# A change to a kernel

A Trainium2 kernel in raw Bass for eight cores. Each change is traced through the code before it is run; then its result is given, and at the end why.

## The inputs

From the reference program:

~~~python
D_MODEL = 4096
BATCH = 4
SEQ = 4096
DEPTH = 1
MEM_LEN = 256
MIX_WIDTH = D_MODEL
GROUP_DIM = 128
CONV_WIDTH = MIX_WIDTH // 2
SCONV_WIDTH = MIX_WIDTH - CONV_WIDTH
N_CONV_GROUPS = CONV_WIDTH // GROUP_DIM
N_SCONV_HEADS = SCONV_WIDTH // GROUP_DIM
IN_WIDTH = 2 * CONV_WIDTH + 3 * SCONV_WIDTH
CONV_KERNEL = 31
SHORT_KERNEL = 3
FFN_KERNEL = 3
D_FF = ((8 * D_MODEL // 3 + 255) // 256) * 256
N_XATTN_HEADS = 4
XATTN_HEAD_DIM = D_MODEL // N_XATTN_HEADS
EPS = 1e-6
kernel_name = "hybrid_conformer_shortconv_xattn_convffn"
def setup_inputs(seed: int = 0) -> dict:
    key = jax.random.key(seed)
    ks = jax.random.split(key, 24)
    def nrm(k, shape, scale):
        return jax.random.normal(k, shape, jnp.float32) * scale
    def gain(k, shape):
        return 1.0 + 0.02 * jax.random.normal(k, shape, jnp.float32)
    L = DEPTH
    return {
        "x": nrm(ks[0], (BATCH, SEQ, D_MODEL), 1.0),
        "mem": nrm(ks[1], (BATCH, MEM_LEN, D_MODEL), 1.0),
        "g_mix": gain(ks[2], (L, D_MODEL)),
        "w_in": nrm(ks[3], (L, D_MODEL, IN_WIDTH), D_MODEL ** -0.5),
        "conv_a_w": nrm(ks[4], (L, CONV_KERNEL, CONV_WIDTH), CONV_KERNEL ** -0.5),
        "conv_a_b": nrm(ks[5], (L, CONV_WIDTH), 0.02),
        "ln_a_g": gain(ks[6], (L, CONV_WIDTH)),
        "ln_a_b": nrm(ks[7], (L, CONV_WIDTH), 0.02),
        "conv_b_w": nrm(ks[8], (L, SHORT_KERNEL, SCONV_WIDTH), SHORT_KERNEL ** -0.5),
        "w_out": nrm(ks[9], (L, MIX_WIDTH, D_MODEL), MIX_WIDTH ** -0.5),
        "g_xattn": gain(ks[10], (L, D_MODEL)),
        "g_mem": gain(ks[11], (D_MODEL,)),
        "w_q": nrm(ks[12], (L, D_MODEL, D_MODEL), D_MODEL ** -0.5),
        "w_k": nrm(ks[13], (L, D_MODEL, D_MODEL), D_MODEL ** -0.5),
        "w_v": nrm(ks[14], (L, D_MODEL, D_MODEL), D_MODEL ** -0.5),
        "w_o": nrm(ks[15], (L, D_MODEL, D_MODEL), D_MODEL ** -0.5),
        "g_ffn": gain(ks[16], (L, D_MODEL)),
        "w_gate": nrm(ks[17], (L, D_MODEL, D_FF), D_MODEL ** -0.5),
        "w_up": nrm(ks[18], (L, D_MODEL, D_FF), D_MODEL ** -0.5),
        "conv_f_w": nrm(ks[19], (L, FFN_KERNEL, D_FF), FFN_KERNEL ** -0.5),
        "w_down": nrm(ks[20], (L, D_FF, D_MODEL), D_FF ** -0.5),
        "g_final": gain(ks[21], (D_MODEL,)),
    }
~~~

## The kernel

This version passes the check below. Parts that the changes do not touch are left out, as marked.

~~~python
import numpy as np
from collections import deque
from contextlib import ExitStack
import concourse.bass as bass
import concourse.mybir as mybir
from concourse.bass_utils import run_bass_kernel_spmd
F32 = mybir.dt.float32
BF16 = mybir.dt.bfloat16
ALU = mybir.AluOpType
AF = mybir.ActivationFunctionType
AX = mybir.AxisListType
D = 4096
SEQ = 4096
TOK_CORE = 2048
HALO = 32
HT = 1024
MEM = 256
INW = 10240
DFF = 11008
FC = 86
EPS = 1e-6
NW = 6
AW = 1058
NSLOT = 130
DP = [(0, 16), (16, 16), (32, 12), (44, 16), (60, 16), (76, 10)]
P_GMIX, P_GX, P_GF, P_GFIN, P_GMEM = 0, 32, 64, 96, 128
# ... lines 27 to 30 left out
P_CBW = P_LNB + 16
P_CFW = P_CBW + 48
P_MASK = P_CFW + FC * 3
P_EPS = P_MASK + 1
NPAR = P_EPS + 1
class T:
    __slots__ = ("name", "w", "r", "dsem", "dcount")
    def __init__(self, name):
        self.name = name
        self.w = None
        self.r = {}
        self.dsem = None
        self.dcount = 0
# ... lines 44 to 49 left out
class Prog:
# ... lines 51 to 72 left out
    def op(self, en, fn, reads=(), writes=()):
# ... lines 74 to 76 left out
        ev = (en, eng.count)
        eng.ops.append(("op", fn, waits, None))
# ... lines 79 to 85 left out
    def dma(self, en, out, in_, semT, reads=(), writes=()):
        eng = self.engs[en]
        waits = self._deps(eng, reads, writes)
        if semT.dsem is None:
            semT.dsem = "d%d" % len(self.dsems)
            self.dsems.append(semT.dsem)
        semT.dcount += 1
        ev = (semT.dsem, 16 * semT.dcount)
        def fn(e):
            i = e.dma_start(out=out, in_=in_)
            return i, i
        eng.ops.append(("dma", fn, waits, semT.dsem))
# ... lines 98 to 104 left out
    def wait_all(self, en, tiles):
        eng = self.engs[en]
        waits = self._deps(eng, [], tiles)
        eng.ops.append(("wait", None, waits, None))
    def emit(self, nc, es):
        sems = {}
        for n in list(self.engs) + self.dsems:
# ... lines 112 to 115 left out
        def make(en):
            eng = self.engs[en]
            def body(e):
                for kind, fn, waits, sig in eng.ops:
# ... lines 120 to 123 left out
                    if kind == "dma" or len(waits) == 0:
# ... lines 125 to 127 left out
                    else:
# ... lines 129 to 131 left out
                        first._wait_ge(sems[waits[0][0]], waits[0][1])
# ... lines 133 to 140 left out
class BG:
# ... lines 142 to 145 left out
    def run(self, budget):
        while self.q and budget > 0:
            cost, fn = self.q.popleft()
            fn()
            budget -= cost
    def drain(self):
        self.run(1e9)
def build():
    nc = bass.Bass("TRN2", target_bir_lowering=False)
# ... lines 155 to 161 stand in the diff
    w_out = din("w_out", [32, 128, 4096])
    w_qt = din("w_q", [4, 16, 128, 2048])
    w_k = din("w_k", [32, 128, 4096])
    w_v = din("w_v", [32, 128, 4096])
    w_o = din("w_o", [4, 16, 128, 2048])
    w_gate = din("w_gate", [FC, 128, 4096])
    w_up = din("w_up", [FC, 128, 4096])
    w_down = din("w_down", [32, 128, FC * 128])
# ... lines 170 to 197 stand in the diff
    cbhist = sb("cbhist", [128, 16, 2], F32)
    ghist = sb("ghist", [128, FC, 2], F32)
    misc = sb("misc", [128, 2 * HT + 4], BF16)
    arena = sb("arena", [128, 4, AW], F32)
    yc = sb("yc", [128, HT + 2], F32)
    a3f = sb("a3f", [128, 2304], BF16)
    sm = sb("sm", [128, 36], F32)
    ps = es.enter_context(nc.psum_tensor("ps", [128, 8, 512], F32))
    RT = [[T("R%d_%d" % (i, c)) for c in range(32)] for i in range(2)]
    RgT = [[T("Rg%d_%d" % (i, c)) for c in range(8)] for i in range(2)]
    wT = [T("w%d" % i) for i in range(NW)]
    parT, constT = T("par"), T("const")
    stT = [T("st0"), T("st1")]
    hstT = [T("hst0"), T("hst1")]
    uhT = [T("uh%d" % j) for j in range(16)]
    cbhT = [T("cbh%d" % j) for j in range(16)]
    ghT = [T("gh%d" % j) for j in range(FC)]
    kvoT = [T("kvo0"), T("kvo1")]
    arT = [T("ar%d" % i) for i in range(4)]
    ycT = T("yc")
    sqT, mixoT = T("sq"), T("mixo")
    smT = T("sm")
    bkT = [T("bk%d" % i) for i in range(8)]
# ... lines 221 to 230 stand in the diff
    sq_ = a3f[:, 0:1056]
    mixo = a3f[:, 1152:2208]
    psf = ps[:, :, :].rearrange("p a b -> p (a b)")
    IN = [(3, 352, 0), (2, 512, 0)]
    ST = [(3, 342, 30), (2, 512, 0)]
# ... lines 236 to 241 stand in the diff
            return [3 * i, 3 * i + 1, 3 * i + 2]
        i = nxt("acc1", 3)
        return [2 * i, 2 * i + 1]
    def av(bk, nb, n):
        return ps[:, bk[0]:bk[0] + nb, 0:n]
    def bT(bk):
        return [bkT[b] for b in bk]
    def v(ap, nb):
        return ap.rearrange("p (b n) -> p b n", b=nb)
    def pc(col):
        return par[:, col:col + 1]
    cnt = {"w": 0, "acc0": 0, "acc1": 0, "kv": 0, "ring": 0, "aux": 0, "tb": 0}
    def nxt(key, n):
        i = cnt.get(key, 0) % n
        cnt[key] = i + 1
        return i
    def act(out, in_, func, reads, writes, **kw):
        def fn(e):
            i = e.activation(out=out, in_=in_, func=func, **kw)
            return i, i
        pg.op("act", fn, reads=reads, writes=writes)
    def tt(out, in0, in1, op, reads, writes):
        def fn(e):
            i = e.tensor_tensor(out=out, in0=in0, in1=in1, op=op)
            return i, i
        pg.op("dve", fn, reads=reads, writes=writes)
    def stt(out, in0, scalar, in1, op0, op1, reads, writes):
        def fn(e):
            i = e.scalar_tensor_tensor(out=out, in0=in0, scalar=scalar, in1=in1, op0=op0, op1=op1)
            return i, i
        pg.op("dve", fn, reads=reads, writes=writes)
    def ts(out, in0, s1, s2, op0, op1, reads, writes):
        def fn(e):
            if s2 is None:
                i = e.tensor_scalar(out=out, in0=in0, scalar1=s1, scalar2=None, op0=op0)
            else:
                i = e.tensor_scalar(out=out, in0=in0, scalar1=s1, scalar2=s2, op0=op0, op1=op1)
            return i, i
        pg.op("dve", fn, reads=reads, writes=writes)
    def recip(out, in_, reads, writes):
        def fn(e):
            i = e.reciprocal(out=out, in_=in_)
            return i, i
        pg.op("dve", fn, reads=reads, writes=writes)
    def mms(lst, reads, writes):
        def fn(e):
            first = last = None
            for (out, lhsT, rhs, s, t) in lst:
                last = e.matmul(out, lhsT=lhsT, rhs=rhs, start=s, stop=t)
                if first is None:
                    first = last
            return first, last
        pg.op("pe", fn, reads=reads, writes=writes)
    def trs(lst, reads, writes):
        def fn(e):
            first = last = None
            for (out, in_, idn) in lst:
                last = e.transpose(out, in_, idn)
                if first is None:
                    first = last
            return first, last
        pg.op("pe", fn, reads=reads, writes=writes)
    def wload(src, n):
# ... lines 305 to 313 stand in the diff
            lst = []
# ... lines 315 to 321 stand in the diff
        return bk
    ring_lists = {}
    busy = set()
    def ring(name):
        lst = ring_lists[name]
        for _ in lst:
            rec = lst[nxt("ring_" + name, len(lst))]
            if rec[2].name not in busy:
                busy.add(rec[2].name)
                return rec
        raise RuntimeError("no free buffer")
    def free(rec):
        busy.discard(rec[2].name)
    e_hst = [(hst[i][:, :], [hstT[i]], hstT[i]) for i in range(2)]
    e_ar = [(arena[:, i, 0:HT + 2], [arT[i]], arT[i]) for i in range(4)]
    e_yc = (yc[:, :], [ycT], ycT)
# ... lines 338 to 357 stand in the diff
        xs = [R[1][:, c, 0:2 * n].bitcast(F32) for c in range(32)]
        for b in range(3):
            for g in range(8):
                pg.dma("sp", R[1][:, 4 * g:4 * g + 4, 0:2 * n].bitcast(F32),
                       xin[4 * g:4 * g + 4, :, b * n:(b + 1) * n].rearrange("c p t -> p c t"),
                       RgT[1][g], writes=RT[1][4 * g:4 * g + 4])
            sqs = [(sq_[:, 0:n], sqT), (mixo[:, 0:n], mixoT)]
# ... lines 365 to 393 stand in the diff
    def kv_unit(wd, dstD, dscr, e_):
        bk, bkt = aux_bank()
# ... lines 396 to 408 stand in the diff
    KT = hst[0][:, 0:HT].bitcast(BF16)
# ... lines 410 to 428 stand in the diff
              wsl[si][:, ec * 256:(ec + 1) * 256], ec == 0, ec == 7) for mc in range(2) for ec in range(8)],
# ... lines 430 to 440 stand in the diff
        bufs = {}
        def load(c):
            rec = ring("in")
            pg.dma("sp", rec[0][:, 0:HT], xin[c][:, HALO + HT:HALO + 2 * HT], rec[2], writes=rec[1])
            bufs[c] = rec
# ... lines 446 to 462 left out
    def norm_items(bg, H, gcol, r, srcs, rname, lead=1):
        bufs = {}
        n, base = NST[H], ST[H][2]
        def load(c):
            rec = ring(rname)
            src, dT = srcs(c)
            pg.dma("sp", rec[0][:, 0:n], src, rec[2], reads=dT, writes=rec[1])
            bufs[c] = rec
        def item(c):
# ... lines 472 to 476 left out
            rec = bufs.pop(c)
            free(rec)
            buf, bT_, _ = rec
            stt(R[r][:, c, base:base + n], buf[:, 0:n], pc(gcol + c), st[H][:, :], ALU.mult, ALU.mult,
# ... lines 481 to 488 stand in the diff
            m = min(4, nk - 4 * g)
            def fn(g=g, m=m):
                pg.dma("sp", R[r][:, 4 * g:4 * g + m, rbase:rbase + n],
                       scr[k0 + 4 * g:k0 + 4 * g + m, :, c0:c0 + n].rearrange("c p t -> p c t"),
                       RgT[r][g], reads=dT[H][k0 + 4 * g:k0 + 4 * g + m], writes=RT[r][4 * g:4 * g + m])
            out.append(fn)
        return out
    fT = [T("f%d" % i) for i in range(NSLOT)]
    fsem = [T("fsem%d" % i) for i in range(24)]
    def inherit(dst, srcs):
        for t in srcs:
            evs = list(t.r.items()) + ([t.w] if t.w is not None else [])
            for sk, val in evs:
                if dst.r.get(sk, 0) < val:
                    dst.r[sk] = val
    def f_loads(b, k0, k1):
        out = []
        k = k0
        while k < k1:
            s0 = (86 * b + k) % NSLOT
            m = min(8, k1 - k, NSLOT - s0)
            def fn(k=k, s0=s0, m=m):
                pg.dma("sp", RR[:, s0 * 512:(s0 + m) * 512], f_scr[b][:, k * 512:(k + m) * 512],
                       fsem[nxt("fsem", 24)], reads=fD[b // 2][k:k + m], writes=fT[s0:s0 + m])
# ... lines 513 to 516 left out
        nb, n, _ = ST[H]
        o = 0 if H == 0 else 2
        bk = acc(H)
# ... lines 520 to 523 left out
        nb, n, _ = ST[H]
# ... lines 525 to 529 left out
        nb, n, _ = ST[H]
        w = nb * n
        bk = acc(H)
        pv = av(bk, nb, n)
        mms([(ps[:, bk[b], 0:n], onesB[:, :], sq_[:, b * n:(b + 1) * n], True, True)
             for b in range(nb)], [sqT, constT], bT(bk))
        act(pv, pv, AF.Ln, [parT], bT(bk), bias=pc(P_EPS))
        act(pv, pv, AF.Exp, [], bT(bk), scale=-0.5)
# ... lines 538 to 552 left out
    def mix_stage(H, slot_hook):
        cq = BG()
        geo = IN[H]
        nb, n, _ = geo
# ... lines 557 to 560 left out
        for j in range(17):
# ... lines 562 to 594 left out
            cq.drain()
# ... lines 596 to 605 left out
            if j >= 1:
                ln_a2(j - 1, H, bl)
            if full:
# ... lines 609 to 763 stand in the diff
    dnbT = []
    for nm, buf, par_t in (("h0", hst[0][:, 0:HT], hstT[0]), ("h1", hst[1][:, 0:HT], hstT[1]),
                           ("mi", misc[:, 0:2 * HT].bitcast(F32), kvoT[0])):
# ... lines 767 to 775 left out
    for i in range(10):
        t = T("kq%d" % i)
        src = yc[:, (i - 8) * 512:(i - 7) * 512] if i >= 8 else arena[:, i // 2, (i % 2) * 512:(i % 2 + 1) * 512]
        keepb.append((src, [t], t))
# ... lines 780 to 786 stand in the diff
        def load(oc):
            rec = ring("dn")
            pg.dma("sp", rec[0], h_scr[oc][:, hb:hb + 512], rec[2], reads=(hD[b // 2][oc],), writes=rec[1])
            bufs[oc] = rec
        def mm(oc, pcs):
# ... lines 792 to 794 left out
            for (k0, m) in pcs:
# ... lines 796 to 803 left out
                mms(lst, [wT[si]] + rd, [bkT[bk]])
        def fini(oc):
            bk = banks[oc]
# ... lines 807 to 813 stand in the diff
        for fn in f_loads(b, 66 if b == 0 else 44, FC):
            fn()
        for oc in range(NF):
            mm(oc, DP[:cut])
        nl = f_loads(b + 1, 0, 44) if b < 3 else []
        for oc in range(32):
            mm(oc, DP[cut:] if oc < NF else DP)
            fini(oc)
            if nl and oc >= NF and oc % 3 == 0:
                nl.pop(0)()
# ... lines 824 to 830 stand in the diff
            return
        for c in range(32):
            buf, bT_, _ = keepb[c]
            stt(buf, buf, pc(P_GFIN + c), stv, ALU.mult, ALU.mult, [svT, parT], bT_)
# ... lines 835 to 841 stand in the diff
            free(rc)
            o = rc[0]
            stt(o, o, pc(P_GFIN + cc), st[b % 2][:, 0:512], ALU.mult, ALU.mult, [stT[b % 2], parT], rc[1])
            pg.dma("sp", out_d[cc][:, b * 512:(b + 1) * 512], o, rc[2], reads=rc[1], writes=(outT[cc],))
        def item(c):
            rec = ring("dn")
# ... lines 848 to 856 left out
    bg0, bgs, bgn = BG(), BG(), BG()
# ... lines 858 to 861 left out
    def hook0(s):
        if s < 8:
            bg0.run(7.0)
        elif s < 50:
            bg0.drain()
# ... lines 867 to 871 left out
        else:
            while kvs:
                kv_unit(*kvs.pop(0))
            bgs.drain()
            bgn.run(3.0 if s % 5 == 4 else 1.3)
    mix_stage(0, hook0)
    bgn.drain()
# ... lines 879 to 884 stand in the diff
            if gvw:
                f, h, i = gvw.pop(0)
                f(h, i)
        if s >= 40 and s % 4 == 0 and ld:
            ld.pop(0)()
    mix_stage(1, hook1)
    while gvw:
        f, h, i = gvw.pop(0)
# ... lines 893 to 934 stand in the diff
        inherit(keepb[22 + i][2], [ycT if i >= 8 else arT[i // 2]])
    bgf = BG()
    for b in range(4):
        dn_stage(b, bgf)
    pg.wait_all("sp", hstT + [ycT] + kvoT + arT + RT[0] + outT + hD[1] + hD[0] + [t for t, _ in dnbT])
# ... lines 940 to 968 left out
def make_in_maps(inp, ncores=8):
    x = np.asarray(inp["x"], np.float32)
    mem = np.asarray(inp["mem"], np.float32)
# ... lines 972 to 980 left out
    pars = [pack_params(small, 0), pack_params(small, 1)]
    maps = []
    for c in range(ncores):
        b, half = c // 2, c % 2
        t0 = half * TOK_CORE
        xi = np.zeros((D, HALO + TOK_CORE), np.float32)
        if half == 0:
            xi[:, HALO:] = x[b, 0:TOK_CORE].T
# ... lines 989 to 995 stand in the diff
def kernel(**inputs):
    key = "full"
# ... lines 998 to 1004 left out
        b, half = c // 2, c % 2
        out[b, half * TOK_CORE:(half + 1) * TOK_CORE] = res.results[c]["out"].reshape(D, TOK_CORE).T
    return out
~~~

## The check

Each version is built for the chip and then run in the instruction-level simulator with its race detector on. The run must end, and the outputs must be finite and agree with the reference within bounds. A version can fail by a data race, a semaphore race, a deadlock, NaN or inf, wrong values, a read of memory that it has not written, or a refusal by the build. The simulator fills memory that was never written with NaN and refuses most reads of bytes that still belong to an earlier tile.

## Change 1, to the kernel above

~~~diff
--- before.py
+++ after.py
@@ -155,7 +155,7 @@
     def din(name, shp):
         return nc.dram_tensor(name, shp, F32, kind="ExternalInput").ap()
     xin = din("xin", [32, 128, HALO + TOK_CORE])
-    memin = din("memin", [32, 128, MEM])
+    memin = din("memin", [16, 128, 2 * MEM])
     par_d = din("params", [128, NPAR])
     id_d = din("ident", [128, 128])
     w_in = din("w_in", [80, 128, 4096])
@@ -170,28 +170,28 @@
     out_d = nc.dram_tensor("out", [32, 128, TOK_CORE], F32, kind="ExternalOutput").ap()
     def scrd(name, shp, dt):
         return nc.dram_tensor(name, shp, dt, kind="Internal").ap()
-    h_scr = scrd("h_scr", [32, 128, 2 + TOK_CORE], F32)
+    h_scr = scrd("h_scr", [32, 128, 64 + TOK_CORE], F32)
+    hx_scr = scrd("hx_scr", [32, 128, HT], BF16)
     mix_scr = scrd("mix_scr", [32, 128, 2 + TOK_CORE], BF16)
     f_scr = scrd("f_scr", [4, 128, FC * 512], BF16)
     kt_scr = scrd("kt_scr", [4, 128, 8 * MEM], BF16)
     vt_scr = scrd("vt_scr", [4, 128, 8 * MEM], BF16)
     g_scr = scrd("g_scr", [2, 128, 64 * MEM], BF16)
-    vw_scr = scrd("vw_scr", [16, 128, 8 * 256], BF16)
+    vw_scr = scrd("vw_scr", [32, 128, 8 * 128], BF16)
     pg = Prog()
     es = ExitStack()
     es.enter_context(nc.allow_low_precision("bf16 matmul operands with fp32 PSUM accumulation"))
     def sb(name, shape, dt):
         return es.enter_context(nc.sbuf_tensor(name, shape, dt))
     NR0 = 32 * (HALO + HT)
-    RR = sb("RR", [128, NSLOT * 512], BF16)
-    R = [RR[:, 0:NR0].rearrange("p (c t) -> p c t", c=32), RR[:, NR0:NSLOT * 512].rearrange("p (c t) -> p c t", c=32)]
+    NR1 = 32 * (HT + 2)
+    RR = sb("RR", [128, NR0 + NR1], BF16)
+    R = [RR[:, 0:NR0].rearrange("p (c t) -> p c t", c=32), RR[:, NR0:NR0 + NR1].rearrange("p (c t) -> p c t", c=32)]
     wsl = [sb("wsl%d" % i, [128, 2048], BF16) for i in range(NW)]
     par = sb("par", [128, NPAR], F32)
     identB = sb("identB", [128, 128], BF16)
     onesB = sb("onesB", [128, 128], BF16)
-    onesBr = sb("onesBr", [128, 128], BF16)
     onesF = sb("onesF", [128, 128], F32)
-    onesR = sb("onesR", [128, 128], F32)
     st = [sb("st0", [128, HT + 2], F32), sb("st1", [128, HT], F32)]
     hst = [sb("hst%d" % i, [128, HT + 2], F32) for i in range(2)]
     uhist = sb("uhist", [128, 16, 30], F32)
@@ -221,10 +221,10 @@
     hD = [[T("hD%d_%d" % (i, c)) for c in range(32)] for i in range(2)]
     mixD = [[T("mixD%d_%d" % (i, c)) for c in range(32)] for i in range(2)]
     fD = [[T("fD%d_%d" % (i, c)) for c in range(FC)] for i in range(2)]
-    ktD = [T("ktD%d" % i) for i in range(4)]
-    vtD = [T("vtD%d" % i) for i in range(4)]
-    gD = [T("gD%d" % i) for i in range(4)]
-    vwD = [T("vwD%d" % i) for i in range(16)]
+    ktD = [T("ktD%d" % i) for i in range(32)]
+    vtD = [T("vtD%d" % i) for i in range(32)]
+    gD = [[T("gD%d_%d" % (i, j)) for j in range(16)] for i in range(4)]
+    vwD = [[T("vwD%d_%d" % (i, h)) for h in range(4)] for i in range(16)]
     u_, y_, cb_, sg_ = [arena[:, i, :] for i in range(4)]
     uT, yT, cbT, sgT = arT
     kvo = [misc[:, 0:512], misc[:, 512:1024]]
@@ -236,6 +236,7 @@
     MN = [(2, 512, 32), (2, 512, 0)]
     NST = [HT + 2, HT]
     HB = [0, HT + 2]
+    HP = [62, HT + 64]
     def acc(H):
         if H == 0:
             i = nxt("acc0", 2)
@@ -305,9 +306,13 @@
         si = nxt("w", NW)
         pg.dma("pool", wsl[si][:, 0:n], src, wT[si], reads=(), writes=(wT[si],))
         return si
-    def chunk(wd, oc, H, r, geo, k0, nk, blocks=None):
+    def wload_bf(src, n, dT):
+        si = nxt("w", NW)
+        pg.dma("pool", wsl[si][:, 0:n], src, wT[si], reads=dT, writes=(wT[si],))
+        return si
+    def chunk(wd, oc, H, r, geo, k0, nk, bk=None):
         nb, n, base = geo
-        bk = acc(H)
+        bk = acc(H) if bk is None else bk
         n0 = (nk + 1) // 2
         for (a, m) in ((0, n0), (n0, nk - n0)):
             si = wload(wd[oc][:, (k0 + a) * 128:(k0 + a + m) * 128], m * 128)
@@ -315,7 +320,7 @@
             for kk in range(m):
                 k = a + kk
                 lw = wsl[si][:, kk * 128:(kk + 1) * 128]
-                for b in (range(nb) if blocks is None else blocks):
+                for b in range(nb):
                     c0 = base + b * n
                     lst.append((ps[:, bk[b], 0:n], lw, R[r][:, k, c0:c0 + n], k == 0, k == nk - 1))
             mms(lst, [wT[si]] + RT[r][a:a + m], bT(bk))
@@ -338,20 +343,19 @@
     e_mi = (misc[:, :].bitcast(F32), kvoT, kvoT[0])
     ring_lists["in"] = e_hst
     ring_lists["att"] = e_hst + [e_yc, e_mi]
+    ring_lists["x1"] = e_hst
     ring_lists["big"] = e_hst + [e_yc, e_mi] + e_ar
     pg.dma("sp", par[:, :], par_d, parT, writes=(parT,))
     pg.dma("sp", yc[:, 0:128], id_d, ycT, writes=(ycT,))
     act(identB[:, :], yc[:, 0:128], AF.Copy, [ycT], [constT])
     def f_init(e):
         e.memset(onesB[:, :], 1.0 / 128.0)
-        e.memset(onesBr[:, :], 1.0 / 4096.0)
-        e.memset(onesF[:, :], 1.0 / 128.0)
         e.memset(cb_[:, 0:2], 0.0)
-        i = e.memset(onesR[:, :], 1.0 / 4096.0)
+        i = e.memset(onesF[:, :], 1.0 / 128.0)
         return i, i
     pg.op("dve", f_init, writes=[constT, cbT])
     def rstd_from(psap, psT, dst, dT):
-        act(dst, psap, AF.Sqrt, psT + [parT], [dT], bias=pc(P_EPS))
+        act(dst, psap, AF.Sqrt, psT + [parT], [dT], bias=pc(P_EPS), scale=1.0 / 32.0)
         recip(dst, dst, [], [dT])
     def start_x():
         n = 352
@@ -365,29 +369,31 @@
             for c in range(32):
                 sb_, sT = sqs[c % 2]
                 act(sb_, xs[c], AF.Square, [RT[1][c]], [sT])
-                mms([(ps[:, 7, 0:n], onesBr[:, :], sb_, c == 0, c == 31)], [sT, constT], [bkT[7]])
+                mms([(ps[:, 7, 0:n], onesB[:, :], sb_, c == 0, c == 31)], [sT, constT], [bkT[7]])
             rd = yc[:, 0:n]
             rstd_from(ps[:, 7, 0:n], [bkT[7]], rd, ycT)
             for c in range(32):
                 stt(R[0][:, c, b * n:(b + 1) * n], xs[c], pc(P_GMIX + c), rd, ALU.mult, ALU.mult,
                     [RT[1][c], ycT, parT], [RT[0][c]])
-    memf = R[1][:, 0:16, :].bitcast(F32).rearrange("p a b -> p (a b)")
-    memn = R[1][:, 16:24, :].rearrange("p a b -> p (a b)")
+    def memf(c):
+        return R[1][:, c // 2, (c % 2) * 512:(c % 2 + 1) * 512].bitcast(F32)
+    def memn(c):
+        return R[1][:, 16 + c // 4, (c % 4) * MEM:(c % 4 + 1) * MEM]
     def mem_items(bg):
         def load():
             for g in range(4):
-                pg.dma("sp", memf[:, g * 2048:(g + 1) * 2048].rearrange("p (c t) -> p c t", t=MEM),
-                       memin[8 * g:8 * g + 8].rearrange("c p t -> p c t"), RgT[1][g],
+                pg.dma("sp", R[1][:, 4 * g:4 * g + 4, 0:1024].bitcast(F32),
+                       memin[4 * g:4 * g + 4].rearrange("c p t -> p c t"), RgT[1][g],
                        writes=RT[1][4 * g:4 * g + 4])
         bg.add(0.1, load)
         def sqs(c):
-            act(sq_[:, 0:MEM], memf[:, c * MEM:(c + 1) * MEM], AF.Square, [RT[1][c // 2]], [sqT])
-            mms([(ps[:, 7, 0:MEM], onesBr[:, :], sq_[:, 0:MEM], c == 0, c == 31)], [sqT, constT], [bkT[7]])
+            act(sq_[:, 0:MEM], memf(c), AF.Square, [RT[1][c // 2]], [sqT])
+            mms([(ps[:, 7, 0:MEM], onesB[:, :], sq_[:, 0:MEM], c == 0, c == 31)], [sqT, constT], [bkT[7]])
         for c in range(32):
             bg.add(0.6, lambda c=c: sqs(c))
         bg.add(2.0, lambda: rstd_from(ps[:, 7, 0:MEM], [bkT[7]], st[1][:, 0:MEM], stT[1]))
         def nm(c):
-            stt(memn[:, c * MEM:(c + 1) * MEM], memf[:, c * MEM:(c + 1) * MEM], pc(P_GMEM + c), st[1][:, 0:MEM],
+            stt(memn(c), memf(c), pc(P_GMEM + c), st[1][:, 0:MEM],
                 ALU.mult, ALU.mult, [RT[1][c // 2], stT[1], parT], [RT[1][16 + c // 4]])
         for c in range(32):
             bg.add(0.45, lambda c=c: nm(c))
@@ -396,13 +402,13 @@
         dst = ps[:, bk, 0:256]
         for kh in range(2):
             si = wload(wd[e_][:, kh * 2048:(kh + 1) * 2048], 2048)
-            mms([(dst, wsl[si][:, kk * 128:(kk + 1) * 128], memn[:, (kh * 16 + kk) * MEM:(kh * 16 + kk + 1) * MEM],
+            mms([(dst, wsl[si][:, kk * 128:(kk + 1) * 128], memn(kh * 16 + kk),
                   kh == 0 and kk == 0, kh == 1 and kk == 15) for kk in range(16)],
                 [wT[si]] + RT[1][16 + kh * 4:20 + kh * 4], bkt)
         kb = nxt("kv", 2)
         act(kvo[kb][:, 0:MEM], dst, AF.Copy, bkt, [kvoT[kb]])
         pg.dma("act", dscr[e_ // 8][:, (e_ % 8) * MEM:(e_ % 8 + 1) * MEM], kvo[kb][:, 0:MEM], kvoT[kb],
-               reads=(kvoT[kb],), writes=(dstD[e_ // 8],))
+               reads=(kvoT[kb],), writes=(dstD[e_],))
     def aux_bank():
         i = 6 + nxt("aux", 2)
         return i, [bkT[i]]
@@ -410,19 +416,21 @@
     VT = hst[1][:, 0:HT].bitcast(BF16)
     def g_unit(h, dp):
         if dp == 0:
-            pg.dma("sp", KT, kt_scr[h], hstT[0], reads=(ktD[h],), writes=(hstT[0],))
+            pg.dma("sp", KT, kt_scr[h], hstT[0], reads=ktD[8 * h:8 * h + 8], writes=(hstT[0],))
         bk, bkt = aux_bank()
         si = wload(w_qt[h, dp], 2048)
         mms([(ps[:, bk, dd * 256:(dd + 1) * 256], wsl[si][:, (dd * 8 + ec) * 128:(dd * 8 + ec + 1) * 128],
               KT[:, ec * MEM:(ec + 1) * MEM], ec == 0, ec == 7) for dd in range(2) for ec in range(8)],
             [wT[si], hstT[0]], bkt)
         kb = nxt("kv", 2)
-        act(kvo[kb], ps[:, bk, :], AF.Copy, bkt, [kvoT[kb]])
+        for dd in range(2):
+            act(kvo[kb][:, dd * 256:(dd + 1) * 256], ps[:, bk, dd * 256:(dd + 1) * 256], AF.Identity, bkt + [parT],
+                [kvoT[kb]], scale=pc(P_GX + 2 * dp + dd))
         pg.dma("act", g_scr[h // 2].rearrange("p (k h m) -> p k h m", h=2, m=MEM)[:, 2 * dp:2 * dp + 2, h % 2, :],
-               kvo[kb].rearrange("p (k m) -> p k m", m=MEM), kvoT[kb], reads=(kvoT[kb],), writes=(gD[h],))
+               kvo[kb].rearrange("p (k m) -> p k m", m=MEM), kvoT[kb], reads=(kvoT[kb],), writes=(gD[h][dp],))
     def vw_unit(h, db):
         if db == 0:
-            pg.dma("sp", VT, vt_scr[h], hstT[1], reads=(vtD[h],), writes=(hstT[1],))
+            pg.dma("sp", VT, vt_scr[h], hstT[1], reads=vtD[8 * h:8 * h + 8], writes=(hstT[1],))
         bk, bkt = aux_bank()
         si = wload(w_o[h, db], 2048)
         mms([(ps[:, bk, mc * 256:(mc + 1) * 256], VT[:, ec * MEM + mc * 128:ec * MEM + mc * 128 + 128],
@@ -430,11 +438,15 @@
             [wT[si], hstT[1]], bkt)
         kb = nxt("kv", 2)
         act(kvo[kb], ps[:, bk, :], AF.Copy, bkt, [kvoT[kb]])
-        pg.dma("act", vw_scr[db][:, h * 512:(h + 1) * 512], kvo[kb], kvoT[kb], reads=(kvoT[kb],), writes=(vwD[db],))
-    def stat_finish(H):
+        kv4 = kvo[kb].rearrange("p (m b t) -> p m b t", m=2, b=2)
+        for b in range(2):
+            ev = pg.dma("act", vw_scr[2 * db + b][:, h * 256:(h + 1) * 256].rearrange("p (m t) -> p m t", m=2),
+                        kv4[:, :, b, :], kvoT[kb], reads=(kvoT[kb],))
+        vwD[db][h].w = ev
+    def stat_finish(H, bk=None):
         nb, n, _ = ST[H]
-        bk = acc(H)
-        mms([(ps[:, bk[b], 0:n], onesR[:, :], st[H][:, b * n:(b + 1) * n], True, True) for b in range(nb)],
+        bk = acc(H) if bk is None else bk
+        mms([(ps[:, bk[b], 0:n], onesF[:, :], st[H][:, b * n:(b + 1) * n], True, True) for b in range(nb)],
             [stT[H], constT], bT(bk))
         rstd_from(av(bk, nb, n), bT(bk), v(st[H][:, :], nb), stT[H])
     def xstat_items(bg):
@@ -481,8 +493,6 @@
                 bT_ + [stT[H], parT], [RT[r][c]])
         for c in range(32):
             bg.add(1.25, lambda c=c: item(c))
-    def hsrc(H):
-        return lambda c: (h_scr[c][:, HB[H]:HB[H] + NST[H]], [hD[H][c]])
     def load_R(r, scr, dT, H, nk, rbase, c0, n, k0=0):
         out = []
         for g in range((nk + 3) // 4):
@@ -609,155 +619,223 @@
                 conv_items(cq, j, H)
                 slot_hook(5 * j + 4)
         ln_b(15, H)
-    def res_chunk(H, oc, pv, bks, nb, rec, base, stats, first, stv, keep=None, svT=None):
+    def res_chunk(H, oc, pv, bks, nb, rec, base, first, stv, keep=None, svT=None, bf=None):
         svT = stT[H] if svT is None else svT
         buf, bT_, sT = rec
         free(rec)
         w = pv.shape[1] * pv.shape[2]
         o, oT = (buf[:, 0:w], bT_) if keep is None else keep
         tt(v(o, nb), v(buf[:, 0:w], nb), pv, ALU.add, bT_ + bks, oT)
-        if stats:
-            if first:
-                act(stv, o, AF.Square, oT, [svT])
+        if bf is not None:
+            dst, dT, sc = bf
+            if sc is None:
+                act(dst, o, AF.Copy, oT, dT)
             else:
-                act(pv, v(o, nb), AF.Square, oT, bks)
+                act(dst, o, AF.Identity, oT + [parT], dT, scale=sc)
+        if first:
+            act(stv, o, AF.Square, oT, [svT])
+        else:
+            act(pv, v(o, nb), AF.Square, oT, bks)
         if keep is None:
             pg.dma("act", h_scr[oc][:, base:base + w], o, sT, reads=oT, writes=(hD[H][oc],))
-        if stats and not first:
+        if not first:
             tt(v(stv, nb), v(stv, nb), pv, ALU.add, bks, [svT])
-    def out_stage(H, bg, budget, hook=None):
-        bufs = {}
-        geo = ST[H]
-        nb, n, _ = geo
-        def load(oc):
-            rec = ring("big")
+    def xload(H, rname):
+        rec = ring(rname)
+        def go(oc):
             c0 = 30 + HB[H]
             pg.dma("sp", rec[0][:, 0:NST[H]], xin[oc][:, c0:c0 + NST[H]], rec[2], writes=rec[1])
-            bufs[oc] = rec
-        load(0)
-        load(1)
+            return rec
+        return go
+    def hload(H, oc, rec):
+        pg.dma("sp", rec[0][:, 0:NST[H]], h_scr[oc][:, HP[H]:HP[H] + NST[H]], rec[2], reads=(hD[H][oc],),
+               writes=rec[1])
+        return rec
+    def out_stage0():
+        nb, n, _ = ST[0]
+        bufs = {}
+        for q in range(2):
+            bufs[q] = xload(0, "big")(q)
         for oc in range(32):
-            bk = chunk(w_out, oc, H, H, geo, 0, 32)
+            bk = chunk(w_out, oc, 0, 0, ST[0], 0, 32)
             if oc + 2 < 32:
-                load(oc + 2)
-            res_chunk(H, oc, av(bk, nb, n), bT(bk), nb, bufs.pop(oc), HB[H], True, oc == 0, st[H][:, :])
-            bg.run(budget)
-            if hook is not None:
-                hook(oc)
-        stat_finish(H)
+                bufs[oc + 2] = xload(0, "big")(oc + 2)
+            res_chunk(0, oc, av(bk, nb, n), bT(bk), nb, bufs.pop(oc), HP[0], oc == 0, st[0][:, :],
+                      bf=(R[1][:, oc, 0:HT + 2], [RT[1][oc]], None))
+    XB = [5, 6]
+    def out1_units():
+        bufs = {}
+        def unit(oc):
+            if oc == 0:
+                bufs[0] = xload(1, "x1")(0)
+            if oc + 1 < 32:
+                bufs[oc + 1] = xload(1, "x1")(oc + 1)
+            bk = chunk(w_out, oc, 1, 1, ST[1], 0, 32, bk=XB)
+            res_chunk(1, oc, av(bk, 2, 512), bT(bk), 2, bufs.pop(oc), HP[1], oc == 0, st[1][:, :],
+                      bf=(sq_[:, 0:HT], [sqT], None))
+            pg.dma("act", hx_scr[oc], sq_[:, 0:HT], sqT, reads=(sqT,), writes=(hxD[oc],))
+        return [lambda oc=oc: unit(oc) for oc in range(32)]
     P_ = a3f
-    aT2 = [sqT, mixoT]
+    TW = (114, 128)
+    PT_T = ([sqT, mixoT], [sqT])
+    def stat_col(H):
+        tw = TW[H]
+        nt = (9, 8)[H]
+        bk, bkt = aux_bank() if H == 0 else (7, [bkT[7]])
+        mms([(ps[0:tw, bk, 2 * i:2 * i + 2], st[H][:, i * tw:(i + 1) * tw], onesF[:, 0:2], True, True)
+             for i in range(nt)], [stT[H], constT], bkt)
+        rc = sm[0:tw, 24:24 + nt]
+        act(rc, ps[0:tw, bk, 0:2 * nt].rearrange("p (t u) -> p t u", u=2)[:, :, 0], AF.Sqrt, bkt + [parT], [smT],
+            bias=par[0:tw, P_EPS:P_EPS + 1], scale=1.0 / 32.0)
+        recip(rc, rc, [], [smT])
+        ts(rc, rc, 1.0 / 32.0, None, ALU.mult, None, [], [smT])
     def t_unit(H, p, tg):
-        tw = (114, 128)[H]
+        tw = TW[H]
         t0, tn = tg
         w = tn * tw
+        lst, ev = [], []
         for hh in range(2):
             h = 2 * p + hh
             prow = arena[:, h, :].bitcast(BF16)[:, 0:2 * NST[H]].rearrange("p (m t) -> p m t", m=2)
-            b, bt = aux_bank()
-            pb = ps[:, b, :].bitcast(BF16)
-            trs([(pb[:, mc * w + q * tw:mc * w + (q + 1) * tw],
-                  P_[0:tw, (q * 2 + hh) * 256 + mc * 128:(q * 2 + hh) * 256 + mc * 128 + 128], identB[0:tw, 0:tw])
-                 for mc in range(2) for q in range(tn)], aT2 + [constT], bt)
-            act(prow[:, :, t0 * tw:t0 * tw + w], pb[:, 0:2 * w].rearrange("p (m t) -> p m t", m=2), AF.Copy,
-                bt, [arT[h]])
-    def s_stage(H, bg, budget):
-        tw = (114, 128)[H]
-        groups = ((0, 3), (3, 3), (6, 3)) if H == 0 else ((0, 3), (3, 3), (6, 2))
-        base = ST[H][2]
+            b = 6 + hh if H == 0 else 7
+            pb = ps[:, b, :].bitcast(BF16)[:, 0:2 * w] if H == 0 else ps[:, b, :].bitcast(BF16)[:, hh * 512:hh * 512 + 2 * w]
+            lst += [(pb[:, mc * w + q * tw:mc * w + (q + 1) * tw],
+                     P_[0:tw, (q * 2 + hh) * 256 + mc * 128:(q * 2 + hh) * 256 + mc * 128 + 128], identB[0:tw, 0:tw])
+                    for mc in range(2) for q in range(tn)]
+            ev.append((prow[:, :, t0 * tw:t0 * tw + w], pb.rearrange("p (m t) -> p m t", m=2), bkT[b], arT[h]))
+        trs(lst, PT_T[H] + [constT], list(dict.fromkeys(e[2] for e in ev)))
+        for (dst, src, b_, a_) in ev:
+            act(dst, src, AF.Copy, [b_], [a_])
+    def s_unit(H, p, tg, b0, mid=None):
+        tw = TW[H]
+        t0, tn = tg
+        sbk = bkT[b0:b0 + tn]
+        for q in range(8):
+            si = nxt("w", NW)
+            pg.dma("pool", wsl[si][:, :], g_scr[p][:, q * 2048:(q + 1) * 2048], wT[si],
+                   reads=gD[2 * p][2 * q:2 * q + 2] + gD[2 * p + 1][2 * q:2 * q + 2], writes=(wT[si],))
+            lst = []
+            for kk in range(4):
+                k = q * 4 + kk
+                for tc in range(tn):
+                    c0 = (t0 + tc) * tw
+                    lst.append((ps[0:tw, b0 + tc, :], R[1][:, k, c0:c0 + tw],
+                                wsl[si][:, kk * 512:(kk + 1) * 512], k == 0, k == 31))
+            mms(lst, [wT[si]] + RT[1][q * 4:q * 4 + 4], sbk)
+            if q == 5 and mid is not None:
+                mid()
+        S3 = ps[0:tw, b0:b0 + tn, :].rearrange("p t (h m) -> p (t h) m", h=2)
+        nt = 2 * tn
+        P3 = P_[0:tw, 0:nt * 256].rearrange("p (t m) -> p t m", m=256)
+        pT = PT_T[H]
+        def fm(e):
+            i = e.reduce_max(out=sm[0:tw, 0:nt], in_=S3, axis=AX.X)
+            return i, i
+        pg.op("dve", fm, reads=sbk, writes=[smT])
+        stt(sm[0:tw, 6:6 + nt].rearrange("p (t h) -> p t h", h=2), sm[0:tw, 0:nt].rearrange("p (t h) -> p t h", h=2),
+            -1.0, sm[0:tw, 24 + t0:24 + t0 + tn].unsqueeze(2).to_broadcast([tw, tn, 2]), ALU.mult, ALU.mult, [], [smT])
+        for i in range(nt):
+            c = 24 + t0 + i // 2
+            act(P3[:, i, :], S3[:, i, :], AF.Exp, sbk + [smT], pT + [smT], bias=sm[0:tw, 6 + i:7 + i],
+                scale=sm[0:tw, c:c + 1], accum_out=sm[0:tw, 12 + i:13 + i])
+        recip(sm[0:tw, 18:18 + nt], sm[0:tw, 12:12 + nt], [], [smT])
+        tt(P3, P3, sm[0:tw, 18:18 + nt].unsqueeze(2).to_broadcast([tw, nt, 256]), ALU.mult, [smT], pT)
+    NPF = 12
+    def pf_rec(i):
+        o = (8 + 2 * i) * 1056
+        return (RR[:, o:o + 2052].bitcast(F32), RT[0][8 + 2 * i:10 + 2 * i], pfT[i])
+    pfT = [T("pf%d" % i) for i in range(NPF)]
+    def s_stage0():
+        stat_col(0)
+        bufs = {i: pf_rec(i) for i in range(NPF)}
         pend = None
-        for ui, (p, tg) in enumerate([(p, tg) for p in range(2) for tg in groups]):
-            t0, tn = tg
-            b0 = 3 * (ui % 2)
-            sbk = bkT[b0:b0 + tn]
-            for q in range(8):
-                si = nxt("w", NW)
-                pg.dma("pool", wsl[si][:, :], g_scr[p][:, q * 2048:(q + 1) * 2048], wT[si],
-                       reads=(gD[2 * p], gD[2 * p + 1]), writes=(wT[si],))
-                lst = []
-                for kk in range(4):
-                    k = q * 4 + kk
-                    for tc in range(tn):
-                        c0 = base + (t0 + tc) * tw
-                        lst.append((ps[0:tw, b0 + tc, :], R[H][:, k, c0:c0 + tw],
-                                    wsl[si][:, kk * 512:(kk + 1) * 512], k == 0, k == 31))
-                mms(lst, [wT[si]] + RT[H][q * 4:q * 4 + 4], sbk)
-                if q == 4 and pend is not None:
-                    t_unit(H, *pend)
-                    pend = None
-                bg.run(budget / 8)
-            S3 = ps[0:tw, b0:b0 + tn, :].rearrange("p t (h m) -> p (t h) m", h=2)
-            nt = 2 * tn
-            P3 = P_[0:tw, 0:nt * 256].rearrange("p (t m) -> p t m", m=256)
-            def fm(e, S3=S3, nt=nt):
-                i = e.reduce_max(out=sm[0:tw, 0:nt], in_=S3, axis=AX.X)
-                return i, i
-            pg.op("dve", fm, reads=sbk, writes=[smT])
-            ts(sm[0:tw, 9:9 + nt], sm[0:tw, 0:nt], -1.0 / 32.0, None, ALU.mult, None, [], [smT])
-            for tc in range(nt):
-                act(P3[:, tc, :], S3[:, tc, :], AF.Exp, sbk + [smT], aT2 + [smT], bias=sm[0:tw, 9 + tc:10 + tc],
-                    scale=1.0 / 32.0, accum_out=sm[0:tw, 18 + tc:19 + tc])
-            recip(sm[0:tw, 27:27 + nt], sm[0:tw, 18:18 + nt], [], [smT])
-            tt(P3, P3, sm[0:tw, 27:27 + nt].unsqueeze(2).to_broadcast([tw, nt, 256]), ALU.mult, [smT], aT2)
+        for ui, (p, tg) in enumerate([(p, tg) for p in range(2) for tg in ((0, 3), (3, 3), (6, 3))]):
+            s_unit(0, p, tg, 3 * (ui % 2), mid=None if pend is None else (lambda a=pend: t_unit(0, *a)))
+            for i in (2 * ui, 2 * ui + 1):
+                hload(0, i, bufs[i])
             pend = (p, tg)
-        return pend
-    def pv_stage(H):
+        t_unit(0, *pend)
+        return bufs
+    def pv_mm(H, oc, bk):
+        nb, n, _ = ST[H]
+        si = wload_bf(vw_scr[oc], 1024, vwD[oc // 2])
+        lst = []
+        for i in range(8):
+            lw = wsl[si][:, i * 128:(i + 1) * 128]
+            prow = arena[:, i // 2, :].bitcast(BF16)
+            for b in range(nb):
+                c0 = (i % 2) * NST[H] + b * n
+                lst.append((ps[:, bk[b], 0:n], lw, prow[:, c0:c0 + n], i == 0, i == 7))
+        mms(lst, [wT[si]] + arT, bT(bk))
+    def pv_stage0(bufs, hook):
+        nb, n, _ = ST[0]
+        for oc in range(32):
+            if 12 <= oc + 3 < 32:
+                bufs[oc + 3] = hload(0, oc + 3, ring("att"))
+            bk = acc(0)
+            pv_mm(0, oc, bk)
+            res_chunk(0, oc, av(bk, nb, n), bT(bk), nb, bufs.pop(oc), HP[0], oc == 0, st[0][:, :],
+                      bf=(R[0][:, oc, 30:HT + 32], [RT[0][oc]], pc(P_GF + oc)))
+            hook(oc)
+        stat_finish(0)
+    def att1_units():
+        out = []
+        st_ = {"pend": None}
+        for p in range(2):
+            for t0 in range(0, 8, 2):
+                def su(p=p, t0=t0):
+                    if st_["pend"] is None:
+                        stat_col(1)
+                    else:
+                        t_unit(1, *st_["pend"])
+                    s_unit(1, p, (t0, 2), 5)
+                    st_["pend"] = (p, (t0, 2))
+                out.append(su)
+        out.append(lambda: t_unit(1, *st_["pend"]))
         bufs = {}
-        nb, n, _ = ST[H]
-        def load(oc):
-            rec = ring("att")
-            pg.dma("sp", rec[0][:, 0:NST[H]], h_scr[oc][:, HB[H]:HB[H] + NST[H]], rec[2], reads=(hD[H][oc],),
-                   writes=rec[1])
-            bufs[oc] = rec
-        load(0)
-        load(1)
-        si = None
+        def pvu(oc):
+            if oc == 0:
+                bufs[0] = hload(1, 0, ring("x1"))
+            if oc + 1 < 32:
+                bufs[oc + 1] = hload(1, oc + 1, ring("x1"))
+            pv_mm(1, oc, XB)
+            res_chunk(1, oc, av(XB, 2, 512), bT(XB), 2, bufs.pop(oc), HP[1], oc == 0, st[1][:, :],
+                      bf=(R[1][:, oc, 0:HT], [RT[1][oc]], pc(P_GF + oc)))
         for oc in range(32):
-            if oc % 2 == 0:
-                si = nxt("w", NW)
-                pg.dma("pool", wsl[si][:, :], vw_scr[oc // 2], wT[si], reads=(vwD[oc // 2],), writes=(wT[si],))
-            bk = acc(H)
-            lst = []
-            for i in range(8):
-                lw = wsl[si][:, i * 256 + (oc % 2) * 128:i * 256 + (oc % 2) * 128 + 128]
-                prow = arena[:, i // 2, :].bitcast(BF16)
-                for b in range(nb):
-                    c0 = (i % 2) * NST[H] + b * n
-                    lst.append((ps[:, bk[b], 0:n], lw, prow[:, c0:c0 + n], i == 0, i == 7))
-            mms(lst, [wT[si]] + arT, bT(bk))
-            if oc + 2 < 32:
-                load(oc + 2)
-            res_chunk(H, oc, av(bk, nb, n), bT(bk), nb, bufs.pop(oc), HB[H], True, oc == 0, st[H][:, :])
-        stat_finish(H)
-    GB = [(cb_, cbT), (u_, uT)]
-    GC = [(yc[:, 0:HT], ycT), (y_[:, 0:HT], yT)]
+            out.append(lambda oc=oc: pvu(oc))
+        out.append(lambda: stat_finish(1, XB))
+        return out
+    GB = [(cb_, [cbT]), (u_, [uT])]
+    GC = [(yc[:, 0:HT], [ycT]), (y_[:, 0:HT], [yT])]
     MO = [(sq_[:, 0:HT], sqT), (mixo[:, 0:HT], mixoT)]
-    def gu_stage(H, bg, budget, hook):
+    mif = misc[:, :].bitcast(F32)
+    def gu_stage(H, hook):
         for fc in range(FC):
-            gb, gbT = GB[fc % 2]
-            gc, gcT = GC[fc % 2]
-            mo, moT = MO[fc % 2]
-            geo = ST[H]
-            nb, n, _ = geo
-            bk = chunk(w_gate, fc, H, H, geo, 0, 32)
             if H == 0:
-                act(v(gb[:, 0:HT + 2], nb), av(bk, nb, n), AF.Copy, bT(bk), [gbT])
-                act(gb[:, 0:2], gb[:, 0:2], AF.Identity, [parT], [gbT], scale=pc(P_MASK))
-                act(ghist[:, fc, :], gb[:, HT:HT + 2], AF.Copy, [gbT], [ghT[fc]])
+                gb, gbT, gc, gcT, mo, moT = yc, [ycT], mif[:, 0:HT], kvoT, mixo[:, 0:HT], mixoT
+                bg_, bu_ = [0, 1, 2], [3, 4]
             else:
-                act(gb[:, 0:2], ghist[:, fc, :], AF.Copy, [ghT[fc]], [gbT])
-                act(v(gb[:, 2:2 + HT], nb), av(bk, nb, n), AF.Copy, bT(bk), [gbT])
+                (gb, gbT), (gc, gcT), (mo, moT) = GB[fc % 2], GC[fc % 2], MO[fc % 2]
+                bg_ = bu_ = None
+            nb, n, _ = ST[H]
+            bk = chunk(w_gate, fc, H, H, ST[H], 0, 32, bk=bg_)
+            if H == 0:
+                tt(v(gb[:, 0:HT + 2], nb), v(st[0][:, :], nb), av(bk, nb, n), ALU.mult, [stT[0]] + bT(bk), gbT)
+                act(gb[:, 0:2], gb[:, 0:2], AF.Identity, [parT], gbT, scale=pc(P_MASK))
+                act(ghist[:, fc, :], gb[:, HT:HT + 2], AF.Copy, gbT, [ghT[fc]])
+            else:
+                act(gb[:, 0:2], ghist[:, fc, :], AF.Copy, [ghT[fc]], gbT)
+                tt(v(gb[:, 2:2 + HT], nb), v(st[1][:, :], nb), av(bk, nb, n), ALU.mult, [stT[1]] + bT(bk), gbT)
             col = P_CFW + fc * 3
-            ts(gc, gb[:, 0:HT], pc(col), None, ALU.mult, None, [gbT, parT], [gcT])
+            ts(gc, gb[:, 0:HT], pc(col), None, ALU.mult, None, gbT + [parT], gcT)
             for k in (1, 2):
-                stt(gc, gb[:, k:k + HT], pc(col + k), gc, ALU.mult, ALU.add, [gbT, parT], [gcT])
-            act(gc, gc, AF.Silu, [], [gcT])
-            bg.run(budget)
-            bk = chunk(w_up, fc, H, H, MN[H], 0, 32)
-            tt(v(mo, 2), v(gc, 2), av(bk, 2, 512), ALU.mult, [gcT] + bT(bk), [moT])
+                stt(gc, gb[:, k:k + HT], pc(col + k), gc, ALU.mult, ALU.add, gbT + [parT], gcT)
+            act(gc, gc, AF.Silu, [], gcT)
+            tt(gc, gc, st[H][:, (2 - 2 * H):(2 - 2 * H) + HT], ALU.mult, [stT[H]], gcT)
+            bk = chunk(w_up, fc, H, H, MN[H], 0, 32, bk=bu_)
+            tt(v(mo, 2), v(gc, 2), av(bk, 2, 512), ALU.mult, gcT + bT(bk), [moT])
             pg.dma("sp", f_scr[2 * H:2 * H + 2, :, fc * 512:(fc + 1) * 512].rearrange("b p t -> p b t"), v(mo, 2), moT,
                    reads=(moT,), writes=(fD[H][fc],))
-            bg.run(budget)
             hook(fc)
     outT = [T("o%d" % c) for c in range(32)]
     dnb = []
@@ -780,7 +858,7 @@
     def dn_stage(b, bg):
         last = b == 3
         NF, cut = 5, (4 if b == 0 else 3)
-        hb = 2 + b * 512
+        hb = 64 + b * 512
         stv, svT = st[b % 2][:, 0:512], stT[b % 2]
         bufs = {}
         banks = {}
@@ -807,7 +885,7 @@
             if oc + 3 < 32:
                 load(oc + 3)
             keep = (keepb[oc][0], keepb[oc][1]) if last else None
-            res_chunk(b // 2, oc, ps[:, bk:bk + 1, :], [bkT[bk]], 1, bufs.pop(oc), hb, True, oc == 0, stv,
+            res_chunk(b // 2, oc, ps[:, bk:bk + 1, :], [bkT[bk]], 1, bufs.pop(oc), hb, oc == 0, stv,
                       keep=keep, svT=svT)
         for q in range(3):
             load(q)
@@ -824,7 +902,7 @@
             bg.run(1.3)
         bg.drain()
         bk = nxt("dnb", 8)
-        mms([(ps[:, bk, :], onesR[:, :], stv, True, True)], [svT, constT], [bkT[bk]])
+        mms([(ps[:, bk, :], onesF[:, :], stv, True, True)], [svT, constT], [bkT[bk]])
         rstd_from(ps[:, bk, :], [bkT[bk]], stv, svT)
         if not last:
             fin_items(bg, b)
@@ -835,7 +913,7 @@
             pg.dma("sp" if c % 2 else "act", out_d[c][:, b * 512:(b + 1) * 512], buf, keepb[c][2],
                    reads=bT_, writes=(outT[c],))
     def fin_items(bg, b):
-        hb = 2 + b * 512
+        hb = 64 + b * 512
         bufs = []
         def fin():
             cc, rc = bufs.pop(0)
@@ -879,6 +957,7 @@
     gvw = []
     for h in range(4):
         gvw += [(g_unit, h, i) for i in range(16)] + [(vw_unit, h, i) for i in range(16)]
+    hxD = [T("hx%d" % c) for c in range(32)]
     ld = load_R(0, mix_scr, mixD, 0, 32, 30, 0, HT + 2)
     def hook1(s):
         for _ in range(2 if s % 3 < 2 else 1):
@@ -893,42 +972,35 @@
         f(h, i)
     while ld:
         ld.pop(0)()
+    out_stage0()
+    pre = s_stage0()
     ld = load_R(1, mix_scr, mixD, 1, 32, 0, HT + 2, HT)
-    def hook2(oc):
-        if oc >= 2 and oc % 2 == 0 and ld:
+    def hook_pv(oc):
+        if oc >= 16 and oc % 2 == 0 and ld:
             ld.pop(0)()
-    nobg = BG()
-    out_stage(0, nobg, 0, hook2)
-    bgn = BG()
-    norm_items(bgn, 0, P_GX, 0, hsrc(0), "big", lead=2)
-    out_stage(1, bgn, 1.5)
-    bgn.drain()
-    bgn = BG()
-    norm_items(bgn, 1, P_GX, 1, hsrc(1), "att")
-    pend = s_stage(0, bgn, 6.0)
-    bgn.drain()
-    t_unit(0, *pend)
-    pv_stage(0)
-    bgn = BG()
-    norm_items(bgn, 0, P_GF, 0, hsrc(0), "att")
-    pend = s_stage(1, bgn, 6.0)
-    bgn.drain()
-    t_unit(1, *pend)
-    pv_stage(1)
-    bgn = BG()
-    ring_lists["gu"] = e_hst
-    norm_items(bgn, 1, P_GF, 1, hsrc(1), "gu", lead=1)
-    gu_stage(0, bgn, 1.3, lambda fc: None)
-    bgn.drain()
+    pv_stage0(pre, hook_pv)
+    o1, a1 = out1_units(), att1_units()
+    ldx = load_R(1, hx_scr, [None, hxD], 1, 32, 0, 0, HT)
+    def hook_gu(fc):
+        if fc >= 2 and o1:
+            o1.pop(0)()
+            if not o1:
+                for fn in ldx:
+                    fn()
+        elif fc >= 37 and a1:
+            a1.pop(0)()
+    gu_stage(0, hook_gu)
+    assert not o1 and not a1
     for sl in range(66):
         inherit(fT[sl], RT[0][sl * 512 // 1056:(sl * 512 + 511) // 1056 + 1])
     ld = f_loads(0, 0, 66)
     def hookg(fc):
         if fc >= 20 and fc % 4 == 0 and ld:
             ld.pop(0)()
-    gu_stage(1, nobg, 0, hookg)
+    gu_stage(1, hookg)
     for sl in range(66, NSLOT):
-        inherit(fT[sl], [RT[1][(sl - 66) // 2]])
+        q0 = (sl - 66) * 512
+        inherit(fT[sl], RT[1][q0 // 1026:(q0 + 511) // 1026 + 1])
     for t, p in dnbT:
         inherit(t, [p] + (kvoT if p is kvoT[0] else []))
     for i in range(10):
@@ -989,7 +1061,7 @@
         else:
             xi[:] = x[b, t0 - HALO:t0 + TOK_CORE].T
         m = {"xin": xi.reshape(32, 128, HALO + TOK_CORE),
-             "memin": np.ascontiguousarray(mem[b].T).reshape(32, 128, MEM), "params": pars[half]}
+             "memin": np.ascontiguousarray(mem[b].T.reshape(16, 2, 128, MEM).transpose(0, 2, 1, 3)).reshape(16, 128, 2 * MEM), "params": pars[half]}
         m.update(wts)
         maps.append(m)
     return maps
~~~

### Trace

**Step 1. Hunks in order.**
- `memin` becomes [16,128,512].
- `h_scr` gains 62 columns, `hx_scr` is new, and `vw_scr` becomes [32,128,1024].
- `RR` becomes NR0+NR1 elements with `R[1]` pitch 1026. `onesBr` and `onesR` go.
- `ktD` and `vtD` get 32 entries, `gD` 4x16, `vwD` 16x4. `HP` is added.
- `wload_bf` is added, and `chunk` takes `bk`.
- The sums use 1/128, with `scale=1/32` in `rstd_from`.
- `memf` and `memn` become functions.
- `g_unit` folds in P_GX, and `vw_unit` stores with two DMAs.
- `hsrc` goes, and `res_chunk` gains `bf`.
- New stages: `out_stage0`, `out1_units`, `stat_col`, `s_unit`, `s_stage0`, `pv_stage0`, `att1_units`. `gu_stage` is altered.
- `hb` is 64-based, and the driver is rewritten, with the `inherit` range for slots 66 and up.

**Step 2. Space and views.** `RR` was 66560 elements and is now 33792+32832=66624, which adds 128 B per partition. The removed ones tiles return 256+512 B. Pitch 1026 is even, so each row starts on 4 bytes and the fp32 bitcasts hold. Net use shrinks.

**Step 3. Memory input.** The host layout puts chunk 2i+j at row i, half j. `memf(c)` reads row c//2, half c%2. The load for g=3 fills rows 12..15. `memn(31)` sits in row 23, columns 768..1023. In `kv_unit`, kh=1 uses c=16..31, rows 20..23, matching `RT[1][20:24]`. Correct.

**Step 4. Constants.** The sum over 128 partitions divided by 128, then times 1/32, is a mean over 4096. All printed users of `onesR` and `onesBr` are renamed. `stat_col` takes the root with the same scale, inverts it, then multiplies by 1/32, the score factor for head width 1024. Its columns 24..32 fit in `sm` (36), clear of max 0..5, negated max 6..11, sum 12..17 and inverse 18..23.

**Step 5. Does one write event per scratch tile still cover every DMA?** `ktD[e_]` is one DMA each, and `g_unit` reads all eight. In `s_unit`, q covers k=4q..4q+3, hence dp=2q and 2q+1, which is `gD[..][2q:2q+2]`.

`vw_unit` puts two DMAs in flight on one `kvoT[kb]` semaphore. The Trainium skill's DMA page warns that an intermediate count proves nothing there. The event kept in `vwD[db][h].w = ev` is the second's, 16(n+1), and earlier DMAs on that semaphore ended before the ACT write of `kvo[kb]`. Nothing later can increment before that buffer is rewritten, so this count means both have landed. The buffer's next writer needs the same value from `reads`. That `pg.dma` returns `ev` depends on lines 98 to 104, which are left out; nothing printed contradicts it.

Layout: source column m*256+b*128+t goes to `vw_scr[2db+b]`, column h*256+m*128+t. `pv_mm` reads i*128 with i=2h+m. They agree.

**Step 6. `h_scr` columns.** H=0 occupies 62..1087 and H=1 1088..2111, the width being 2112. `dn_stage` b=0 reads from 64 (token 0), b=1 ends at 1087, b=2 starts at 1088. Each block stays with its `hD[b//2]`.

**Step 7. `out_stage0`.** Three "big" records are live at most. Matmuls read `R[0]`; the bf16 copy of 1026 values goes to `R[1]` row oc under `RT[1][oc]`, which fits the new pitch. Previously this stage preloaded mix half 1 into `R[1]`; that preload now comes later.

**Step 8. `s_stage0`.** `stat_col(0)` reads the finished square sums under `stT[0]`: nine tiles of 114 make 1026. The nine `start=True` groups share one bank, but each is a single matmul on its own columns, and clearing bits leaves data.

Units alternate banks 0..2 and 3..5, with transposes in 6 and 7. Unit 1 at q=5 runs `t_unit` for unit 0 before unit 1 rewrites `P_`. The last `t_unit` follows the loop. Transpose offsets such as 114*2=228 B and 342*2=684 B are word aligned, with even counts, as the PSUM page requires for 2-byte transposes. P for six tiles spans 1536 columns under both `sqT` and `mixoT`.

For the bias, `stt` gives -max*rstd/32 and Exp scales by the same column; index 24+t0+i//2 matches the (t h) order. With P_GX folded into G at chunk 2dp+dd, unnormalised h gives the former scores.

**Step 9. Prefetch into `R[0]`: can row writes hit a live buffer?** Buffer i covers rows 8+2i and 9+2i, 2052 of 2112 elements. `res_chunk(oc)` writes row oc. Row 8 belongs to buffer 0, used at oc=0; row 31 to buffer 11, used at oc=11. Each is consumed before its rows are rewritten, and the store from it is a read of the same `RT[0]` tiles, which the row write waits on. At oc=9 the first ring load fetches 12; at oc=12 records 12..15 are live, exactly the four in "att".

**Step 10. Loads of `R[1]`.** `hook_pv` fires at oc=16,18,...,30, eight times for eight items. The score reads of `RT[1]` precede them and are tracked.

**Step 11. Interleaving in `gu_stage(0)`.** `o1` pops at fc=2..33. The pop at 33 empties it and issues `ldx`, which waits on `hxD` and on mix readers of `RT[1]`. `a1` has 8+1+32+1=42 items, for fc=37..78, so the asserts hold.

Banks: gate 0..2, up 3..4, side work 5..6, column stat and transposes 7. Buffers: gate uses `yc` and `misc`, its product uses `mixo`; side work uses `hst`, `sq_`, arena and `st[1]`. With H=1, P is four tiles, 1024 columns, inside `sq_`, so `PT_T[1]` omitting `mixoT` is right. The two transposed heads in bank 7 take bf16 columns 0..511 and 512..1023. The "x1" ring has at most two live records.

`pvu` writes `R[1]` rows only after the last `s_unit`, and the arena is read through `arT`. `stat_finish(1, XB)` comes last, before `gu_stage(1)`.

**Step 12. Deferred norm.** h*P_GF goes through the weights. The gate PSUM is multiplied by `st`, and the activated gate by `st[0][:, 2:1026]` or `st[1][:, 0:1024]`, matching MN bases 32 and 0 over a first stored column of 30 and 0. Both branches get one rstd each. DVE reads a single PSUM operand in each.

**Step 13. Tail.** Slots below 66 end at 33792=NR0. Slot 129 starts at 32256 inside `R[1]`; its last element 32767 maps to row 31. The range formula covers slots that straddle rows.

**Step 14. Weighing.** No printed line yields a fault. The riskiest access is the paired `vw_scr` store on one semaphore, closed by `vwD[db][h].w = ev` holding the full count. The prefetch over `R[0]` is next, closed by the `RT[0][8 + 2 * i:10 + 2 * i]` tiles. Remaining doubt lies in the omitted bookkeeping lines. The forecast is a pass.

Verdict before the run: it passes the check (chance of passing: 80 in 100).

### Result

The version passed the check.

## Why change 1 passed

A near version failed with a data race:

~~~text
RaceCondition: Single-core race (core 0)
WRITE(a3f) without proper synchronization with prior op READ(a3f) which is PE instruction #32024, but this WRITE is only synchronized with PE instructions through #32014.
Prior Instruction I-32740 :  PE Matmult out=[dt.float32@ps_set+3072:[[4096, 128], [1, 512]]] in=[dt.bfloat16@arena_set+4744:[[8464, 128], [1, 512]], dt.bfloat16@a3f_set+1152:[[2304, 128], [1, 128]]] start_tensor_calc=False stop_tensor_calc=False tile_size=(128, 128) tile_position=(0, 0) 
[cut]
~~~

From that version to this one (the hunks that bear on the fault; 7 others are left out):

~~~diff
--- before.py
+++ after.py
@@ -306,4 +306,8 @@
         si = nxt("w", NW)
         pg.dma("pool", wsl[si][:, 0:n], src, wT[si], reads=(), writes=(wT[si],))
+        return si
+    def wload_bf(src, n, dT):
+        si = nxt("w", NW)
+        pg.dma("pool", wsl[si][:, 0:n], src, wT[si], reads=dT, writes=(wT[si],))
         return si
     def chunk(wd, oc, H, r, geo, k0, nk, bk=None):
@@ -749,23 +757,15 @@
         t_unit(0, *pend)
         return bufs
-    vwslot = [0]
     def pv_mm(H, oc, bk):
         nb, n, _ = ST[H]
-        if oc % 2 == 0:
-            vwslot[0] = nxt("w", NW) if H == 0 else NW
-            si = vwslot[0]
-            pg.dma("pool" if H == 0 else "sp", vsl[si][:, :], vw_scr[oc // 2], vslT[si], reads=(vwD[oc // 2],),
-                   writes=(vslT[si],))
-        si = vwslot[0]
+        si = wload_bf(vw_scr[oc], 1024, vwD[oc // 2])
         lst = []
         for i in range(8):
-            lw = vsl[si][:, i * 256 + (oc % 2) * 128:i * 256 + (oc % 2) * 128 + 128]
+            lw = wsl[si][:, i * 128:(i + 1) * 128]
             prow = arena[:, i // 2, :].bitcast(BF16)
             for b in range(nb):
                 c0 = (i % 2) * NST[H] + b * n
                 lst.append((ps[:, bk[b], 0:n], lw, prow[:, c0:c0 + n], i == 0, i == 7))
-        mms(lst, [vslT[si]] + arT, bT(bk))
-    vsl = wsl + [P_[:, 0:2048]]
-    vslT = wT + [sqT]
+        mms(lst, [wT[si]] + arT, bT(bk))
     def pv_stage0(bufs, hook):
         nb, n, _ = ST[0]
~~~

The new overlap that bears on the fault is attention for half 1 inside `gu_stage(0, hook_gu)`. Both work in `a3f`: side work uses `sq_` (columns 0 to 1055), and the product `mo` uses `mixo` (1152 to 2207). The code's rule is that waits follow T names, not addresses, so every side access must stay below 1152 or name `mixoT`.

Score units keep to it: four tiles fill 1024 columns under `PT_T[1]`, `[sqT]`. For the value weights, `si = wload_bf(vw_scr[oc], 1024, vwD[oc // 2])` and `lw = wsl[si][:, i * 128:(i + 1) * 128]` use a weight slot with its own `wT[si]`.

The near version used `P_[:, 0:2048]` under `vslT = wT + [sqT]`. Columns 1152 to 2047 therefore lay in `mixo` without `mixoT`. The message's PE read of `a3f` at 1152, 128 wide, is i=4 of an odd `oc` (4*256+128). Its arena offset 4744 is 2*2116+512, again i=4 with b=1, and ps 3072 is bank 6, the second of `XB`. The unsynchronised write is likely the `tt` into `mo`; the message names only WRITE(a3f). PE instructions through #32014 were covered, #32024 was not.

The trace in hindsight. Step 11 decided most of it: side work in `sq_`, product in `mixo`, P at 1024 columns. It never said where `pv_mm` takes its weights during that overlap, which is what the near version got wrong. Step 14 ranked the paired `vw_scr` store and the `R[0]` prefetch as riskiest instead.



Step 5 rested on left-out lines for the value returned by `pg.dma`; the pass settles that doubt for the simulator. The bookkeeping doubt of step 14 is settled to the same extent. A chip was not run.

To carry over. When a stage is moved to run beside another and dependencies follow named tiles, list the column range of each operand in a shared buffer, weight slots included, and check that its tile names cover the whole range.
